# A change to a kernel

A Trainium2 kernel in raw Bass. Each change is traced through the code before it is run; then its result is given, and at the end why.

## The inputs

From the reference program:

~~~python
D_MODEL = 1024
BATCH = 1
SEQ = 1024
DEPTH = 1
MEM_LEN = 256
EXPAND = 2
D_MIX = EXPAND * D_MODEL
GLA_HEADS = 4
GLA_HEAD_K = 128
GLA_HEAD_V = 256
GLA_KEY_WIDTH = GLA_HEADS * GLA_HEAD_K
GLA_VAL_WIDTH = GLA_HEADS * GLA_HEAD_V
GLA_LOWRANK = 16
GLA_GATE_TAU = 16.0
HGRN_HEADS = 4
HGRN_HEAD_DIM = 128
HGRN_WIDTH = HGRN_HEADS * HGRN_HEAD_DIM
LB_FLOOR = 1e-30
XATTN_HEADS = 4
XATTN_HEAD_DIM = 128
XATTN_WIDTH = XATTN_HEADS * XATTN_HEAD_DIM
SPLIT_SIZES = (GLA_KEY_WIDTH, GLA_KEY_WIDTH, GLA_VAL_WIDTH, GLA_LOWRANK,
               HGRN_WIDTH, HGRN_WIDTH, HGRN_WIDTH,
               XATTN_WIDTH,
               D_MIX)
D_IN_PROJ = 6160
CHUNK = 16
NORM_EPS = 1e-6
PLE_DIM = 256
CHUNK_2 = 128
A_GROUPS = 8
A_GROUP_DIM = D_MODEL // A_GROUPS
A_WIDTH = A_GROUPS * A_GROUP_DIM
B_HEADS = 8
B_QK_DIM = 64
B_V_DIM = 2 * B_QK_DIM
B_QK_WIDTH = B_HEADS * 2 * B_QK_DIM
B_WIDTH = B_HEADS * B_V_DIM
Q_BLOCK = 128
ROPE_THETA = 10000.0
LN_EPS = 1e-5
RMS_EPS = 1e-5
def setup_inputs(seed=0):
    out = dict(first_inputs(seed))
    for name, value in second_inputs(seed + 1).items():
        if name != "x":
            out[name + "_2"] = value
    return out
def setup_inputs(seed=0):
    import zlib
    import numpy as np
    out = dict(_drawn_inputs(seed))
    spreads = {}
    factors = {'gla_b_gate': 3.449,
     'a_ln_g_2': 35.718,
     'a_ln_b_2': 64.0,
     'a_b_s_2': 8.0,
     'b_lam_q1_2': 3.693,
     'b_lam_k1_2': 8.0,
     'b_lam_q2_2': 64.0,
     'b_lam_k2_2': 64.0,
     'b_subln_g_2': 8.0}
    for name, (base, spread) in spreads.items():
        noise = np.random.default_rng([zlib.crc32(name.encode()), seed]).standard_normal(out[name].shape)
        drawn = base * np.exp(spread * noise) if base else spread * noise
        out[name] = __import__('jax').numpy.asarray(drawn.astype(out[name].dtype))
    for name, factor in factors.items():
        out[name] = (out[name] * factor).astype(out[name].dtype)
    return out
~~~

## The kernel

This version passes the check below. Parts that the changes do not touch are left out, as marked.

~~~python
from contextlib import ExitStack
import concourse.bass as bass
import concourse.mybir as mybir
import numpy as np
F32 = mybir.dt.float32
F32R = mybir.dt.float32r
I32 = mybir.dt.int32
ACT = mybir.ActivationFunctionType
ALU = mybir.AluOpType
AX = mybir.AxisListType
P = 128
TOK = 1024
D = 1024
KT = D // P
NT = TOK // P
HALF = 512
CB = 256
SLOTS = 4
MEM = 256
MT = MEM // P
# ... lines 21 to 23 left out
TAU = 16.0
HEADS = 4
LEVELS = 7
CH = HALF // P
UNIT = 2 * P
UNITS = TOK // UNIT
FIRST = 4
BLK = P // 2
KINDS = LEVELS + 1
# ... lines 33 to 47 left out
NORM, MEMN, GLAB, HLB, GLAN, HGN, XAN, SUBG, E1, E2, ROOT = 0, 8, 16, 20, 24, 26, 27, 28, 29, 30, 31
def build(nc, I, out):
    def dram(name, shape):
        return nc.dram_tensor(name, shape, F32, kind="Internal").ap()
    feat1 = dram("feat1", [ROWS1, TOK])
    tok1 = dram("tok1", [TOK, 1536])
    logg = dram("logg", [8 * P, TOK])
# ... lines 55 to 64 left out
    with ctx:
        def sb(name, shape, dt=F32, where=ctx):
            return where.enter_context(nc.sbuf_tensor(name, shape, dt))
# ... lines 68 to 71 left out
        cols = sb("cols", [P, 32])
        lbc = sb("lbc", [P, 8, HEADS])
        lst = sb("lst", [P, NT, 16])
        small = sb("small", [P, 64])
        at_hi = sb("at_hi", [P, KT, TOK], F32R)
        at_lo = sb("at_lo", [P, KT, TOK], F32R)
        w_raw = sb("w_raw", [P, 2, KT, CB])
        w_hi = [sb(f"w_hi{b}", [P, KT, CB], F32R) for b in range(2)]
        w_lo = [sb(f"w_lo{b}", [P, KT, CB], F32R) for b in range(2)]
        stage = sb("stage", [P, SLOTS, HALF])
        fill = sb("fill", [P, 2, TOK])
        fill_slots = [fill[:, 0, :], fill[:, 1, :]] + [stage[:, n:n + 2, :].rearrange("p a n -> p (a n)") for n in (0, 2)]
        with ExitStack() as own:
            x0 = sb("x0", [P, NT, D], F32, own)
            mem_in = sb("mem_in", [P, MT, D], F32, own)
            mem_t = sb("mem_t", [P, KT, MEM], F32, own)
            w_mem = sb("w_mem", [P, 2, KT, CB], F32, own)
            mkT = sb("mkT", [P, HEADS, MEM], F32, own)
            mv = sb("mv", [P, MT, HEADS * P], F32, own)
        with ExitStack() as own:
            gl_raw = sb("gl_raw", [P, KT, P], F32, own)
            gl_hi = sb("gl_hi", [P, KT, P], F32R, own)
# ... lines 94 to 111 stand in the diff
            rkT = sb("rec_kT", [P, 2, P], F32, own)
            ron = sb("rec_on", [P, 2, 2 * P], F32, own)
            rjunk = sb("rec_junk", [P, 2 * P], F32, own)
            rmx = sb("rec_mx", [P, 2, HALF], F32, own)
            rfill, rM = fill[:, 0, :], fill[:, 1, 0:KINDS * BLK].rearrange("p (l n) -> p l n", n=BLK)
        with ExitStack() as own:
            X = sb("X", [P, NT, D], F32, own)
            with ExitStack() as part:
                bc = sb("bc", [P, 2, D], F32, part)
                xj = sb("xj", [P, D], F32, part)
                branch = sb("branch", [P, KT, TOK], F32, part)
            with ExitStack() as part:
                cmk = sb("ca_mk", [P, HEADS, MEM], F32, part)
                cmv = sb("ca_mv", [P, MT, HEADS * P], F32, part)
                cq = sb("ca_q", [P, 2, TOK], F32, part)
# ... lines 127 to 137 left out
        with ExitStack() as own:
            sv = sb("sm_v", [P, 2, D], F32, own)
            su = sb("sm_u", [P, 2, 8, P], F32, own)
            sz = sb("sm_z", [P, 2, 8, P], F32, own)
            sws = sb("sm_ws", [P, 8, P], F32, own)
            sbs = sb("sm_bs", [P, 8, P], F32, own)
            sgb = sb("sm_gb", [P, 2, D], F32, own)
            swm = sb("sm_wmask", [P, P], F32, own)
            sst = sb("sm_stats", [P, 2, 6], F32, own)
# ... lines 147 to 171 left out
        ps_a = bank(2, 2)
        ps_b = bank(4, 2)
        ps_6, ps_7 = bank(6)[:, 0, :], bank(7)[:, 0, :]
        ps_fill = [ps_a[:, 0, :], ps_a[:, 1, :], ps_b[:, 0, :], ps_b[:, 1, :]]
# ... lines 176 to 183 left out
        w_loaded = [sem("w_loaded0"), sem("w_loaded1")]
        w_high = sem("w_high")
# ... lines 186 to 192 left out
        fill_hi = sem("fill_hi")
        fill_lo = sem("fill_lo")
# ... lines 195 to 206 left out
        def root(pool, to, of, eps, sem_, between):
            shape = list(of.shape)
            pool.tensor_tensor(to, of, cols[:, eps:eps + 1].broadcast_to(shape), ALU.add).then_inc(sem_, 1)
            pool.wait_ge(sem_, between)
            pool.tensor_tensor(to, to, cols[:, ROOT:ROOT + 1].broadcast_to(shape), ALU.pow).then_inc(sem_, 1)
# ... lines 212 to 228 left out
        gemm1 = [
# ... lines 230 to 249 left out
        def gemm_sp(sp, segs):
            with sp.Fori(segs[0].first // 2 + 1, min((segs[-1].first + segs[-1].n) // 2 + 1, TOTAL_BLOCKS // 2)) as pair:
                load_pair(sp, pair)
# ... lines 253 to 256 left out
        def low_of(pool, segs):
            with pool.Fori(segs[0].first // 2 + 1, min((segs[-1].first + segs[-1].n) // 2 + 1, TOTAL_BLOCKS // 2)) as it:
                for b in range(2):
                    split_low(pool, it, b)
# ... lines 261 to 265 left out
        def gemm_part(pe, s, it, b, i, part, filled=None):
# ... lines 267 to 326 left out
        class Beside:
            def __init__(self, h0, h1, segs, shares):
                self.h0, self.h1, self.segs = h0, h1, alternate(segs, h0) if len(segs) > 1 or h0 else segs
                self.parts = len(segs) * 8 * PARTS
                self.cuts = [round(self.parts * sum(shares[:n]) / sum(shares)) for n in range(len(shares) + 1)]
            def products(self, pe, it, slot, filled=None):
                for n in range(self.cuts[slot], self.cuts[slot + 1]):
                    pair, b, i, part = n // (8 * PARTS), n // (4 * PARTS) % 2, n // PARTS % 4, n % PARTS
                    gemm_part(pe, self.segs[pair], it, b, i, part, filled if n < 4 * PARTS else None)
            def tiles(self, slot):
                return range(self.cuts[slot] // PARTS, self.cuts[slot + 1] // PARTS)
            def results(self, act, it, slot):
                for n in self.tiles(slot):
                    s, b, i = self.segs[n // 8], n // 4 % 2, n % 4
                    if s.func is not None:
                        evacuate(act, s, it, b, i)
                    if i == 3:
                        split_high(act, s, it, b)
            def sums(self, dve, it, slot):
                for n in self.tiles(slot):
                    sum_tile(dve, self.segs[n // 8], it, n // 4 % 2, n % 4)
            def lows(self, pool, it, slot):
                for n in self.tiles(slot):
                    if n % 4 == 3:
                        split_low(pool, it * len(self.segs) + (self.segs[0].g0 // 2 + n // 8 + 1), n // 4 % 2)
            def weights(self, sp, it):
                for n in range(len(self.segs)):
                    load_pair(sp, it * len(self.segs) + (self.segs[0].g0 // 2 + n + 1))
        beside_cross = Beside(0, HEADS // 2, gemm_out[0], [2, 2, 2, 2] * 4)
        SLOT_SHARES = [6] + sum([[1.5 + 0.25 * qb, 1.5] for qb in range(NT)], []) + [3]
        beside_attention = (
            Beside(0, 2, [Segment(4, "T", ACT.Copy, tok2, VA), Segment(4, "F", ACT.Copy, feat2, UA)], SLOT_SHARES),
            Beside(2, 4, [Segment(4, "F", ACT.Copy, feat2, ZA), Segment(4, "T", ACT.Copy, tok2, PG)], SLOT_SHARES),
# ... lines 360 to 366 stand in the diff
        def sum_tile(dve, s, it, b, i):
            dve.wait_ge(tile_done, it * 8 + (4 * (s.g0 + b) + i + 9))
            x = X[:, 2 * i:2 * i + 2, bass.ds(it * (2 * CB) + (s.at0 + b * CB), CB)]
            nc.vector.tensor_tensor(x, ps_gemm[i % 2].rearrange("p (t n) -> p t n", t=2), x, ALU.add).then_inc(tile_out, 1)
# ... lines 371 to 376 left out
        def all_stored(eng, segs):
            for n in range(SLOTS):
                eng.wait_ge(stored[n], 16 * (segs[-1].u_end + 1))
# ... lines 380 to 382 left out
        memw_ld = [sem("memw_ld0"), sem("memw_ld1")]
        mem_st = sem("mem_st")
        scaled, mem_tp, mem_ev, mem_prod, mem_out = (
            sem(n) for n in ("scaled", "mem_tp", "mem_ev", "mem_prod", "mem_out"))
        def p0_sp(sp):
# ... lines 388 to 401 stand in the diff
                             I["w_mem"][(n + 2) * P:(n + 3) * P, :]).then_inc(memw_ld[n], 16)
            sp.wait_ge(mem_out, 8)
            sp.dma_start(mk_dram, mkT[:].rearrange("p h m -> p (h m)")).then_inc(mem_st, 16)
            sp.dma_start(mv_dram, mv[:].rearrange("p t n -> p (t n)")).then_inc(mem_st, 16)
            sp.wait_ge(mem_st, 32)
        def p0_act(act):
            junk = stage[:].rearrange("p (a b) n -> p a (b n)", a=2)
            for t in range(MT + NT):
                act.wait_ge(mem_ld if t < MT else part_in[(t - MT) // 2], 16)
                if t >= 2:
                    act.wait_ge(ss_done, t - 1)
                nc.scalar.activation(junk[:, t % 2], mem_in[:, t, :] if t < MT else x0[:, t - MT, :], ACT.Square,
                                     scale=D ** -0.5, accum_out=small[:, t:t + 1]).then_inc(ss_done, 1)
            act.wait_ge(consts_in, 48)
            for k in range(KT):
# ... lines 417 to 435 stand in the diff
                    to, of = mkT[:, n, :], ps_6 if n % 2 == 0 else ps_7
                else:
# ... lines 438 to 449 stand in the diff
            for k in range(KT):
                if k >= 4:
                    pe.wait_ge(mem_ev, k - 3)
                for t in range(MT):
                    last = nc.tensor.transpose(ps_fill[k % 4][:, t * P:(t + 1) * P],
# ... lines 455 to 460 stand in the diff
                if n >= 2:
                    pe.wait_ge(mem_out, n - 1)
                o = (ps_6 if n % 2 == 0 else ps_7)[:, 0:MEM]
                for k in range(KT):
                    half = slice((n % 2) * P, (n % 2 + 1) * P)
                    a, b = ((w_mem[:, blk % 2, k, half], mem_t[:, k, :]) if n < 4 else
# ... lines 467 to 473 stand in the diff
                if k == 0:
                    pe.wait_ge(ready, before + CH * (h + 1))
                if n0 + n >= 4:
                    pe.wait_ge(fill_lo, n0 + n - 3)
                for j in range(CH):
                    last = nc.tensor.transpose(ps_fill[n % 4][:, j * P:(j + 1) * P],
                                               x[:, CH * h + j, k * P:(k + 1) * P], ident[:])
                last.then_inc(fill_tp, 1)
        def p0_pool(pool):
            pool.wait_ge(consts_in, 48)
            for t in range(MT + NT):
                pool.wait_ge(ss_done, t + 1)
                root(pool, small[:, 16 + t:17 + t], small[:, t:t + 1], E1, rs_done, 2 * t + 1)
            for b in range(2):
                pool.wait_ge(w_high, b + 1)
                pool.tensor_tensor(w_lo[b][:], w_raw[:, b, :, :], w_hi[b][:].bitcast(F32),
                                   ALU.subtract).then_inc(w_split, 1)
        gl_ld, gl_high, gl_low, gl_prod, gl_out = (sem(n) for n in ("gl_ld", "gl_high", "gl_low", "gl_prod", "gl_out"))
        z_prod, z_in, g_act, g_dve, g_st = (sem(n) for n in ("z_prod", "z_in", "g_act", "g_dve", "g_st"))
# ... lines 493 to 495 left out
        def p1_sp(sp):
            sp.dma_start(gl_raw[:].rearrange("p k n -> p (k n)"), I["w_glr"]).then_inc(gl_ld, 16)
            sp.dma_start(w_up[:], I["w_up"]).then_inc(gl_ld, 16)
# ... lines 499 to 505 stand in the diff
            pe.wait_ge(gl_low, 1)
            for h in range(2):
                for k in range(KT):
                    ah, al = [x[:, k, h * HALF:(h + 1) * HALF] for x in (at_hi, at_lo)]
# ... lines 510 to 513 left out
            for n in (1, 3):
                gemm_pe(pe, gemm1[max(n - 1, 1):n + 1])
                low_rank_gates(pe, n - 1)
                low_rank_gates(pe, n)
            gemm_pe(pe, gemm1[4:])
# ... lines 519 to 527 left out
        def p1_act(act):
            act.wait_ge(gl_ld, 32)
            nc.scalar.activation(gl_hi[:], gl_raw[:], ACT.Copy).then_inc(gl_high, 1)
            act.wait_ge(lb_dve, 1)
            nc.scalar.activation(lbc[:, 1, :], lbc[:, 0, :], ACT.Exp).then_inc(lb_act, 1)
# ... lines 533 to 535 left out
            nc.scalar.activation(lbc[:, 4, :], lbc[:, 3, :], ACT.Ln).then_inc(lb_act, 1)
            nc.scalar.activation(lbc[:, 5, :], lbc[:, 2, :], ACT.Ln, bias=1.0, scale=-1.0).then_inc(lb_act, 1)
            gemm_act(act, gemm1[:1])
            for h in range(2):
                act.wait_ge(gl_prod, h + 1)
                nc.scalar.activation(glrT[:, h * HALF:(h + 1) * HALF], ps_b[0:16, h, :], ACT.Copy).then_inc(gl_out, 1)
            for n in (1, 3):
                heads = (n - 1, n)
                gemm_act(act, gemm1[n:n + 1])
                for h in heads:
                    act.wait_ge(z_prod, h + 1)
                    if h >= 2:
                        act.wait_ge(g_dve, h + 1)
                    nc.scalar.activation(lz[:, h % 2, :], (ps_a, ps_b)[h % 2][:].rearrange("p a n -> p (a n)"),
                                         ACT.Identity, bias=cols[:, GLAB + h:GLAB + h + 1]).then_inc(z_in, 1)
                gemm_act(act, gemm1[n + 1:n + 2])
# ... lines 552 to 572 stand in the diff
                evacuate(act, s, it, 0, 2)
                evacuate(act, s, it, 0, 3)
                split_high(act, s, it, 0)
                evacuate(act, s, it, 1, 0)
                act.wait_ge(g_dve, it * 8 + (d + 5))
                nc.scalar.activation(k, k, ACT.Exp).then_inc(g_act, 1)
                nc.scalar.activation(e, e, ACT.Exp).then_inc(g_act, 1)
                evacuate(act, s, it, 1, 1)
                act.wait_ge(g_act, it * 5 + (a + 4))
                nc.scalar.activation(e, e, ACT.Ln, bias=1.0).then_inc(g_act, 1)
                evacuate(act, s, it, 1, 2)
# ... lines 584 to 590 stand in the diff
        def p1_dve(dve):
            dve.wait_ge(gl_high, 1)
            nc.vector.tensor_tensor(gl_lo[:], gl_raw[:], gl_hi[:].bitcast(F32), ALU.subtract).then_inc(gl_low, 1)
            hl = cols[:, HLB:HLB + HEADS]
            nc.vector.tensor_tensor(lbc[:, 0, :], hl, hl, ALU.subtract).then_inc(lb_dve, 1)
# ... lines 596 to 598 left out
            link(dve, nc.vector.tensor_tensor(lbc[:, 2, :], lbc[:, 1, :], lbc[:, 1, :], ALU.subtract))
# ... lines 600 to 602 left out
            link(dve, nc.vector.tensor_tensor(lbc[:, 5, :], lbc[:, 5, :], lbc[:, 4, :], ALU.subtract))
            link(dve, nc.vector.tensor_scalar(lbc[:, 6, :], lbc[:, 2, :], -1.0, 1.0, ALU.mult, ALU.add))
            for n in range(2):
                for h in range(2):
                    z = lz[:, h, :]
# ... lines 608 to 626 stand in the diff
                dve.wait_ge(g_dve, it * 8 + (d + 2))
                dve.wait_ge(k_st, it * 16 + 16)
                nc.vector.tensor_tensor(k, t, z, ALU.subtract).then_inc(g_dve, 1)
                dve.wait_ge(g_dve, it * 8 + (d + 3))
                nc.vector.tensor_scalar(z, t, diff, None, ALU.add).then_inc(g_dve, 1)
                dve.wait_ge(g_dve, it * 8 + (d + 4))
                nc.vector.scalar_tensor_tensor(e, z, -1.0, z, ALU.mult, ALU.min).then_inc(g_dve, 1)
                dve.wait_ge(g_dve, it * 8 + (d + 5))
                nc.vector.tensor_scalar(z, z, 0.0, None, ALU.max).then_inc(g_dve, 1)
                dve.wait_ge(g_dve, it * 8 + (d + 6))
                dve.wait_ge(g_st, it * 16 + 16 * HEADS)
                dve.wait_ge(g_act, it * 5 + (a + 5))
                nc.vector.scalar_tensor_tensor(g, z, floor, e, ALU.add, ALU.add).then_inc(g_dve, 1)
                nc.vector.tensor_scalar(k, k, rest, None, ALU.mult).then_inc(g_dve, 1)
        r_const, r_in_g = sem("r_const"), sem("r_in_g")
# ... lines 642 to 660 left out
        gla = Mixer(2, 1.0 / TAU, feat1[Q1:, :], feat1[K1:, :], 0)
# ... lines 662 to 672 left out
        def load_gates(sp, head, h):
            sp.dma_start(rb[:, half(h)], logg[bass.ds(row_of(sp, head), P), half(h)]).then_inc(r_in_b[h], 16)
        def load_qk(sp, row, mixer, h):
            for to, of in ((rq, mixer.q), (rk, mixer.k)):
                sp.dma_start(to[:, half(h)], of[bass.ds(row, P), half(h)]).then_inc(r_in_qk[h], 16)
        def load_values(sp, head, mixer, h):
            w = mixer.nv * P
            col = head * w + mixer.at if isinstance(head, int) else sp.snap(head * w + mixer.at)
            sp.dma_start(rv[:, CH * h:CH * (h + 1), 0:w], tok1[half(h), bass.ds(col, w)].rearrange("(t p) n -> p t n", p=P)
                         ).then_inc(r_in_v[h], 16)
        def mixed(sp, head, mixer):
            w = mixer.nv * P
            return bass.ds(head * w + mixer.at if isinstance(head, int) else sp.snap(head * w + mixer.at), w)
        def load_gate(sp, head, mixer, h):
            rows = mixed(sp, head, mixer)
            sp.dma_start(rgt[:, 0:mixer.nv, :], feat1[GATE:GATE + 2 * D, half(h)][rows, :].rearrange("(v p) n -> p v n", p=P)
                         ).then_inc(r_in_g, 16)
# ... lines 690 to 703 stand in the diff
            every_head(sp, head_sp)
            sp.wait_ge(r_st, 16 * (2 * 2 * HEADS + 1))
        def head_sp(sp, head, mixer, after):
            if mixer is hgrn:
                fill_gla(sp, head, 0)
            if after:
# ... lines 710 to 713 left out
                load_qk(sp, row, after, 0)
# ... lines 715 to 737 left out
        def fill_gla(sp, head, p):
            row = 2 * (head - HEADS) * P + p * P if isinstance(head, int) else sp.snap(head * (2 * P) - 2 * HEADS * P + p * P)
            sp.wait_ge(r_st, 16 * (2 * HEADS + 1))
            sp.wait_ge(fill_lo, head * 2 + (FILL_OF + p))
            sp.dma_start(rfill, mixT[bass.ds(row, P), :]).then_inc(r_fill, 16)
        def fill_gla_high(act, head, p):
            act.wait_ge(r_fill, head * 32 + (16 * p + 16 - 32 * HEADS))
# ... lines 745 to 761 left out
        def exponents(dve, head, mixer, u, part):
            here = unit_tokens(u)
            if part == 0:
                dve.wait_ge(r_in_b[u // 2], head * 16 + 16)
                nc.vector.tensor_tensor_scan(rb[:, here], reset[:], rb[:, here], 0.0, ALU.mult, ALU.add).then_inc(r_b, 1)
                dve.wait_ge(r_b, head * 4 + (u + 1))
                dve.wait_ge(r_o, head * 8 + (2 * u + 2))
            for j in part_levels(part):
                s = P >> (j + 1)
                d1, d2 = block_halves(rZ[:, u, j, :], s)
                b1, b2 = block_halves(rb[:, here], s)
                mid = b1[:, :, s - 1:s].broadcast_to([P, UNIT // (2 * s), s])
                nc.vector.tensor_tensor(d1, mid, b1, ALU.subtract)
                last = nc.vector.tensor_tensor(d2, b2, mid, ALU.subtract)
            if part == 1:
                b3 = rb[:, here].rearrange("p (c n) -> p c n", n=P)
                last = nc.vector.tensor_tensor(rZ[:, u, KS, :].rearrange("p (c n) -> p c n", n=P),
                                               b3[:, :, P - 1:P].broadcast_to([P, 2, P]), b3, ALU.subtract)
            last.then_inc(r_D, 1)
            if part == 1:
                dve.wait_ge(r_in_qk[u // 2], head * 32 + 32)
                dve.wait_ge(r_E, head * 16 + (4 * u + 2))
                nc.vector.tensor_tensor(rZ[:, u, QS, :], rZ[:, u, QS, :], rq[:, here], ALU.mult).then_inc(r_Q, 1)
        def decays(act, head, mixer, u, part):
            here = unit_tokens(u)
            act.wait_ge(r_D, head * 8 + (2 * u + part + 1))
            z = rZ[:, u, 0:FIRST, :] if part == 0 else rZ[:, u, FIRST:KS + 1, :]
            nc.scalar.activation(z, z, ACT.Exp, scale=mixer.scale).then_inc(r_E, 1)
            if part == 0:
                nc.scalar.activation(rZ[:, u, QS, :], rb[:, here], ACT.Exp, scale=mixer.scale).then_inc(r_E, 1)
                ends = rb[:, here].rearrange("p (c n) -> p c n", n=P)[:, :, P - 1]
                act.wait_ge(r_S, head * 7 + min(2 * u + 2, 7))
                nc.scalar.activation(rdec[:, 2 * u:2 * u + 2], ends, ACT.Exp, scale=mixer.scale).then_inc(r_E, 1)
        def operands(pool, head, mixer, u, part):
            here = unit_tokens(u)
            if part == 0:
                pool.wait_ge(r_in_qk[u // 2], head * 32 + 32)
            pool.wait_ge(r_E, head * 16 + (4 * u + (1, 4)[part]))
            for j in part_levels(part):
                s = P >> (j + 1)
                z1, z2 = block_halves(rZ[:, u, j, :], s)
                k1, _ = block_halves(rk[:, here], s)
                _, q2 = block_halves(rq[:, here], s)
                pool.tensor_tensor(z1, z1, k1, ALU.mult)
                last = pool.tensor_tensor(z2, z2, q2, ALU.mult)
            if part == 1:
# ... lines 808 to 815 stand in the diff
                if after or c + 3 < 2 * UNITS:
                    operands(pool, *ahead(head, mixer, after, c + 3))
# ... lines 818 to 826 stand in the diff
            every_head(dve, head_dve_rec)
        def head_dve_rec(dve, head, mixer, after):
            w = mixer.nv * P
            for c in range(NT):
                then = (head, c + 1) if c < NT - 1 else (head + 1, 0) if after else None
                if after or c + 4 < 2 * UNITS:
                    exponents(dve, *ahead(head, mixer, after, c + 4))
# ... lines 834 to 840 left out
                if c < NT - 1:
# ... lines 842 to 845 left out
                    else:
                        nc.vector.scalar_tensor_tensor(rS[:, 0:w], rS[:, 0:w], rdec[:, c:c + 1], ps_6[:, 0:w],
                                                       ALU.mult, ALU.add).then_inc(r_S, 1)
# ... lines 849 to 857 left out
        def rec_sum(dve, head, c):
            dve.wait_ge(r_M, head * 8 + (c + 3))
            nc.vector.tensor_reduce(rC[:], rM[:, 0:LEVELS].rearrange("p l n -> p n l"), AX.X, ALU.add).then_inc(r_C, 1)
        def rec_place(dve, head, c):
            dve.wait_ge(r_C, head * 8 + (c + 1))
            dve.wait_ge(r_o, head * 8 + (c - 1 + 8))
            nc.vector.tensor_scalar(rsc[:, c % 2, 0:BLK], rC[:], upper[:, 0:1], None, ALU.mult)
            nc.vector.scalar_tensor_tensor(rsc[:, c % 2, BLK:P], rC[:], upper[:, 1:2], rM[:, LEVELS, :], ALU.mult,
                                           ALU.add).then_inc(r_R, 1)
        def gated(dve, head, mixer, c):
# ... lines 868 to 872 left out
            for v in range(mixer.nv):
                n = GLAN + v if mixer is gla else HGN
                last = nc.vector.scalar_tensor_tensor(rmx[:, v, tok], ps_7[:, v * P:(v + 1) * P], cols[:, n:n + 1],
# ... lines 876 to 883 stand in the diff
            w = mixer.nv * P
            for c in range(NT):
                if c + 1 < NT - 1:
# ... lines 887 to 892 left out
                nc.scalar.activation(rjunk[:, 0:w], r_banks[c % 2][:, 0:w], ACT.Square, scale=w ** -0.5,
                                     accum_out=small[:, c:c + 1]).then_inc(r_ss, 1)
                if after or c + 4 < 2 * UNITS:
                    decays(act, *ahead(head, mixer, after, c + 4))
# ... lines 897 to 899 left out
        def normed(act, head, mixer, c):
# ... lines 901 to 903 left out
            nc.scalar.activation(ron[:, c % 2, 0:w], r_banks[c % 2][:, 0:w], ACT.Copy,
                                 scale=small[:, 8 + c:9 + c]).then_inc(r_on, 1)
        def rec_keys(act, head, c):
            act.wait_ge(r_kt, head * 7 + (c + 1))
            act.wait_ge(r_kv, head * 7 + (max(c - 1, 0) + 1))
            nc.scalar.activation(rkT[:, c % 2, :], ps_b[:, 0, 0:P], ACT.Copy).then_inc(r_kTe, 1)
# ... lines 910 to 972 left out
        XSCALE = P ** -0.5
# ... lines 974 to 1031 left out
        def p3_act(act):
            with act.Fori(0, PAIRS) as it:
                for j, hf, n in halves():
                    beside_cross.results(act, it, 4 * n)
                    act.wait_ge(c_nm, it * 4 + (n + 1))
                    for b in range(CH):
                        nc.scalar.activation(cp[:, b, :], ps_a[:, b // 2, (b % 2) * MEM:(b % 2 + 1) * MEM], ACT.Exp,
                                             bias=small[:, 4 + b:5 + b], scale=XSCALE,
# ... lines 1040 to 1190 left out
        DSCALE = DK ** -0.5
# ... lines 1192 to 1370 left out
        def attention_exp(act, it, qb):
            act.wait_ge(d_a, it * 8 + (qb + 1))
            for m, ps in enumerate((ps_a, ps_b)):
                act.wait_ge(d_nm, it * 16 + (2 * qb + m + 1))
                n = (qb + 1) * P
                nc.scalar.activation(dp[:, m, 0:n], ps[:].rearrange("p a n -> p (a n)")[:, 0:n], ACT.Exp,
                                     bias=small[:, 2 + m:3 + m], scale=DSCALE,
# ... lines 1378 to 1433 left out
        s_const, s_in_v, s_in_u = sem("s_const"), [sem("s_in_v0"), sem("s_in_v1")], [sem("s_in_u0"), sem("s_in_u1")]
        s_ws, s_vn, s_st1, s_rs, s_f = (sem(n) for n in ("s_ws", "s_vn", "s_st1", "s_rs", "s_f"))
        s_p = credited("s_p", "pe", 2)
        s_y = credited("s_y", "dve", 2)
        LOOP = NT // 4
        def p7_sp(sp):
            for to, of in ((sws[:].rearrange("p g n -> p (g n)"), I["ws"]), (swm[:], I["wmask"]),
                           (sbs[:].rearrange("p g n -> p (g n)"), I["bs"].partition_broadcast(P)),
                           (sgb[:, 0, :], I["a_ln_g"].partition_broadcast(P)),
                           (sgb[:, 1, :], I["a_ln_b"].partition_broadcast(P))):
                sp.dma_start(to, of).then_inc(s_const, 16)
            with sp.Fori(0, LOOP) as it:
                for j in range(4):
                    n = it * 4 + j
                    row = sp.snap(it * (4 * P) + j * P)
                    sp.wait_ge(s_p, n + 1)
                    sp.wait_ge(s_y, n + 1)
                    sp.dma_start(sv[:, j % 2, :], tok2[bass.ds(row, P), VA:VA + D]).then_inc(s_in_v[j % 2], 16)
                    for to, at in ((su, UA), (sz, ZA)):
                        sp.dma_start(to[:, j % 2], feat2[at:at + D, bass.ds(row, P)].rearrange("(g p) n -> p g n", p=P)
                                     ).then_inc(s_in_u[j % 2], 16)
                    if j == 1:
# ... lines 1456 to 1507 stand in the diff
                nc.vector.tensor_tensor(at_lo[:, k, :], branch[:, k, :], at_hi[:, k, :].bitcast(F32),
                                        ALU.subtract).then_inc(fill_lo, 1)
        def p7_pe(pe):
            with pe.Fori(0, LOOP) as it:
                for j in range(4):
# ... lines 1513 to 1519 stand in the diff
                                                sws[:, g, :], start=True, stop=True)
                    last.then_inc(s_p, 1)
        m_in = [sem("m_in0"), sem("m_in1")]
        e_in = [sem("e_in0"), sem("e_in1")]
# ... lines 1524 to 1529 left out
        def p9_sp(sp):
            sp.dma_start(pT[:], I["pT"].rearrange("(k p) n -> p k n", p=P)).then_inc(e_in_p, 16)
            with sp.Fori(0, 2) as it:
# ... lines 1533 to 1537 left out
                for n in range(8):
# ... lines 1539 to 1541 left out
                    for to, of in ((mga, feat2[GA:GA + D, tok]), (mgb, feat2[GB:GB + D, tok]), (mpb, prodB[:, tok])):
                        sp.dma_start(to[:, n % 2, :], of[bass.ds(row, P), :]).then_inc(m_in[n % 2], 16)
                    t = slice(n * P, (n + 1) * P)
                    sp.wait_ge(e_out, it * 8 + (n + 1))
                    sp.dma_start(peg[:, n % 2, :], tok2[t, PG:PG + D][:, bass.ds(half_col, HALF)]).then_inc(e_in[n % 2], 16)
                    sp.dma_start(X[:, n, bass.ds(half_col, HALF)], x2_dram[t, bass.ds(half_col, HALF)]).then_inc(e_in[n % 2], 16)
            sp.wait_ge(fill_lo, FILLED3 + 3 * KT)
            for n, of in enumerate(("ln_g", "ln_b")):
                sp.dma_start(bc[:, n, :], I[of].partition_broadcast(P)).then_inc(bc_in, 16)
# ... lines 1551 to 1555 left out
        def p9_pe(pe):
            pe.wait_ge(s_y, NT + 2)
# ... lines 1558 to 1572 left out
        def p9_act(act):
# ... lines 1574 to 1588 left out
            for t in range(NT):
                act.wait_ge(l_nb, t + 1)
                nc.scalar.activation(X[:, t, :], X[:, t, :], ACT.Identity, scale=lst[:, t, 2:3],
                                     bias=lst[:, t, 3:4]).then_inc(l_x, 1)
# ... lines 1593 to 1648 left out
        def last_shift(pool, t):
            pool.wait_ge(l_g, t + 1)
            pool.tensor_tensor(X[:, t, :], X[:, t, :], bc[:, 1, :], ALU.add).then_inc(l_out, 1)
        block = ctx.enter_context(nc.Block())
        @block.sync
        def _(sp):
# ... lines 1655 to 1665 left out
            all_stored(sp, gemm2)
            phase_end(sp, 5)
            p8_sp(sp)
            all_stored(sp, beside_attention[-1].segs)
# ... lines 1670 to 1672 left out
            all_stored(sp, gemm_b)
            sp.wait_ge(s_y, NT + 2)
            p9_sp(sp)
        @block.gpsimd
        def _(pool):
# ... lines 1678 to 1684 stand in the diff
            p3_pool(pool)
            p4_pool(pool)
            phase_end(pool, 4)
# ... lines 1688 to 1762 left out
def kernel(**inputs):
# ... lines 1764 to 1804 left out
    feed, I = {}, {}
    for name, v in arrays.items():
        v = np.ascontiguousarray(v)
        feed[f"in_{name}"] = v
        I[name] = nc.dram_tensor(f"in_{name}", v.shape, mybir.dt.from_np(v.dtype), kind="ExternalInput").ap()
# ... lines 1810 to 1813 left out
~~~

## The check

Each version is built for the chip and then run in the instruction-level simulator with its race detector on. The run must end, and the outputs must be finite and agree with the reference within bounds. A version can fail by a data race, a semaphore race, a deadlock, NaN or inf, wrong values, a read of memory that it has not written, or a refusal by the build. The simulator fills memory that was never written with NaN and refuses most reads of bytes that still belong to an earlier tile.

## Change 1, to the kernel above

~~~diff
--- before.py
+++ after.py
@@ -94,18 +94,19 @@
             gl_lo = sb("gl_lo", [P, KT, P], F32R, own)
             glrT = sb("glrT", [16, TOK], F32, own)
             w_up = sb("w_up", [16, HEADS * P], F32, own)
-            lz, lt, le, lg = [sb(f"gate_{n}", [P, 2, TOK], F32, own) for n in ("z", "t", "e", "g")]
+            lz = sb("gate_z", [P, 2, TOK], F32, own)
+            lt, le, lg = zip(*[[sb(f"gate_{n}{m}", [P, TOK], F32, own) for n in ("t", "e", "g")] for m in (1, 0)][::-1])
             lk = sb("gate_k", [P, TOK], F32, own)
             lf = sb("gate_f", [P, HEADS, TOK], F32, own)
         with ExitStack() as own:
             rq, rk, rb = [sb(f"rec_{n}", [P, TOK], F32, own) for n in ("q", "k", "b")]
+            reset = sb("reset", [P, UNIT], F32, own)
+            lmask = sb("lmask", [P, KINDS, BLK], F32, own)
+            upper = sb("upper", [P, 2], F32, own)
             rZ = sb("rec_z", [P, UNITS, LEVELS + 2, UNIT], F32, own)
             rv = sb("rec_v", [P, NT, 2 * P], F32, own)
             rgt = sb("rec_gate", [P, 2, HALF], F32, own)
-            lmask = sb("lmask", [P, KINDS, BLK], F32, own)
-            upper = sb("upper", [P, 2], F32, own)
             rC = sb("rec_sums", [P, BLK], F32, own)
-            reset = sb("reset", [P, UNIT], F32, own)
             rS = sb("rec_state", [P, 2 * P], F32, own)
             rdec = sb("rec_dec", [P, NT], F32, own)
             rsc = sb("rec_scores", [P, 2, P], F32, own)
@@ -360,7 +361,7 @@
             Beside(4, 8, [Segment(8, "F", ACT.Copy, feat2, GA)], SLOT_SHARES),
         )
         gemm_b = [Segment(4, "F", ACT.Copy, prodB, 0)]
-        beside_mixing = Beside(0, NT // 4, gemm_b, [1] * 4)
+        beside_mixing = Beside(0, NT // 4, gemm_b, [12, 7, 7, 6])
         gemm_a = [Segment(4, "F", None, None, 0)]
         gemm_last = [Segment(2, "T", None, None, c) for c in (0, 2 * CB)]
         assert Segment.g == TOTAL_BLOCKS
@@ -388,14 +389,14 @@
             sp.dma_start(mem_in[:], I["mem"].rearrange("(t p) d -> p t d", p=P)).then_inc(mem_ld, 16)
             for to, of in ((ident, "ident"), (cols, "cols"), (causal, "causal")):
                 sp.dma_start(to[:], I[of]).then_inc(consts_in, 16)
-            for n in range(2):
-                sp.dma_start(w_mem[:, n, :, :].rearrange("p k n -> p (k n)"),
-                             I["w_mem"][n * P:(n + 1) * P, :]).then_inc(memw_ld[n], 16)
             for t in range(0, NT, 2):
                 sp.dma_start(x0[:, t:t + 2, :], I["x"][t * P:(t + 2) * P, :].rearrange("(t p) d -> p t d", p=P)
                              ).then_inc(part_in[t // 2], 16)
             with sp.Fori(0, 1) as pair:
                 load_pair(sp, pair)
+            for n in range(2):
+                sp.dma_start(w_mem[:, n, :, :].rearrange("p k n -> p (k n)"),
+                             I["w_mem"][n * P:(n + 1) * P, :]).then_inc(memw_ld[n], 16)
             for n in range(2):
                 sp.wait_ge(mem_prod, 2 * n + 2)
                 sp.dma_start(w_mem[:, n, :, :].rearrange("p k n -> p (k n)"),
@@ -417,19 +418,25 @@
                 act.wait_ge(mem_tp, k + 1)
                 nc.scalar.activation(mem_t[:, k, :], ps_fill[k % 4][:, 0:MEM], ACT.Copy,
                                      scale=cols[:, MEMN + k:MEMN + k + 1]).then_inc(mem_ev, 1)
+            for b in range(2):
+                act.wait_ge(w_loaded[b], 16)
+                nc.scalar.activation(w_hi[b][:], w_raw[:, b, :, :], ACT.Copy).then_inc(w_high, 1)
             for n in range(2 * KT):
                 act.wait_ge(fill_tp, n + 1)
                 nc.scalar.activation(at_hi[:, n % KT, n // KT * HALF:(n // KT + 1) * HALF], ps_fill[n % 4], ACT.Copy,
                                      scale=cols[:, NORM + n % KT:NORM + n % KT + 1]).then_inc(fill_hi, 1)
-            for b in range(2):
-                act.wait_ge(w_loaded[b], 16)
-                nc.scalar.activation(w_hi[b][:], w_raw[:, b, :, :], ACT.Copy).then_inc(w_high, 1)
         def p0_dve(dve):
             for t in range(MT + NT):
                 dve.wait_ge(rs_done, 2 * t + 2)
                 rs = small[:, 16 + t:17 + t]
                 x = mem_in[:, t, :] if t < MT else x0[:, t - MT, :]
                 nc.vector.tensor_scalar(x, x, rs, None, ALU.mult).then_inc(scaled, 1)
+            for n in range(2 * KT):
+                k, h = n % KT, n // KT
+                dve.wait_ge(fill_hi, n + 1)
+                nc.vector.scalar_tensor_tensor(
+                    at_lo[:, k, h * HALF:(h + 1) * HALF], ps_fill[n % 4], cols[:, NORM + k:NORM + k + 1],
+                    at_hi[:, k, h * HALF:(h + 1) * HALF].bitcast(F32), ALU.mult, ALU.subtract).then_inc(fill_lo, 1)
             for n in range(8):
                 dve.wait_ge(mem_prod, n + 1)
                 if n < 4:
@@ -438,12 +445,6 @@
                     blk, t = (n - 4) // 2, n % 2
                     to, of = mv[:, t, blk * CB:(blk + 1) * CB], ps_6 if n % 2 == 0 else ps_7
                 nc.vector.tensor_copy(to, of[:, 0:MEM]).then_inc(mem_out, 1)
-            for n in range(2 * KT):
-                k, h = n % KT, n // KT
-                dve.wait_ge(fill_hi, n + 1)
-                nc.vector.scalar_tensor_tensor(
-                    at_lo[:, k, h * HALF:(h + 1) * HALF], ps_fill[n % 4], cols[:, NORM + k:NORM + k + 1],
-                    at_hi[:, k, h * HALF:(h + 1) * HALF].bitcast(F32), ALU.mult, ALU.subtract).then_inc(fill_lo, 1)
         def p0_pe(pe):
             pe.wait_ge(consts_in, 48)
             pe.wait_ge(scaled, MT)
@@ -455,6 +456,7 @@
                                                mem_in[:, t, k * P:(k + 1) * P], ident[:])
                 last.then_inc(mem_tp, 1)
             pe.wait_ge(mem_ev, KT)
+            fill_transposes(pe, x0, 0, scaled, MT)
             for n in range(8):
                 blk = n // 2
                 pe.wait_ge(memw_ld[blk % 2], 16 * (blk // 2 + 1))
@@ -467,7 +469,6 @@
                             (mem_t[:, k, half], w_mem[:, blk % 2, k, :]))
                     last = nc.tensor.matmul(o, a, b, start=(k == 0), stop=(k == KT - 1))
                 last.then_inc(mem_prod, 1)
-            fill_transposes(pe, x0, 0, scaled, MT)
         def fill_transposes(pe, x, n0, ready, before):
             for n in range(2 * KT):
                 k, h = n % KT, n // KT
@@ -499,7 +500,10 @@
             gemm_sp(sp, gemm1[:4])
             all_stored(sp, gemm1[:1])
             sp.dma_start(lf[:], feat1[HF:HF + HEADS * P, :].rearrange("(h p) n -> p h n", p=P)).then_inc(hf_ld, 16)
-            gemm_sp(sp, gemm1[4:])
+            gemm_sp(sp, gemm1[4:5])
+            all_stored(sp, gemm1[:4])
+            first_sp(sp)
+            gemm_sp(sp, gemm1[5:])
             all_stored(sp, gemm1)
         def p1_pe(pe):
             gemm_pe(pe, gemm1[:1], lambda k, h: h * KT + k)
@@ -552,21 +556,22 @@
                 d = 2 * (n - 1)
                 for h in heads:
                     act.wait_ge(g_dve, d + h % 2 + 1)
-                    nc.scalar.activation(le[:, h % 2, :], lt[:, h % 2, :], ACT.Exp).then_inc(g_act, 1)
+                    nc.scalar.activation(le[h % 2][:], lt[h % 2][:], ACT.Exp).then_inc(g_act, 1)
                 for h in heads:
                     act.wait_ge(g_act, d + h % 2 + 1)
-                    nc.scalar.activation(le[:, h % 2, :], le[:, h % 2, :], ACT.Ln, bias=1.0).then_inc(g_act, 1)
+                    nc.scalar.activation(le[h % 2][:], le[h % 2][:], ACT.Ln, bias=1.0).then_inc(g_act, 1)
                 for h in heads:
                     act.wait_ge(g_dve, d + h % 2 + 3)
-                    act.dma_start(logg[h * P:(h + 1) * P, :], lg[:, h % 2, :]).then_inc(g_st, 16)
+                    act.dma_start(logg[h * P:(h + 1) * P, :], lg[h % 2][:]).then_inc(g_st, 16)
             gemm_act(act, gemm1[5:6])
+            first_act(act)
             s = gemm1[6]
             with act.Fori(0, HEADS) as it:
                 a, d = 2 * HEADS, 2 * HEADS
-                e, k = le[:, 0, :], lk[:]
+                e, k = le[0][:], lk[:]
                 evacuate(act, s, it, 0, 0)
                 act.wait_ge(g_dve, it * 8 + (d + 1))
-                nc.scalar.activation(e, lt[:, 0, :], ACT.Exp).then_inc(g_act, 1)
+                nc.scalar.activation(e, lt[0][:], ACT.Exp).then_inc(g_act, 1)
                 evacuate(act, s, it, 0, 1)
                 act.wait_ge(g_act, it * 5 + (a + 1))
                 nc.scalar.activation(e, e, ACT.Ln, bias=1.0).then_inc(g_act, 1)
@@ -584,7 +589,7 @@
                 evacuate(act, s, it, 1, 3)
                 split_high(act, s, it, 1)
                 act.wait_ge(g_dve, it * 8 + (d + 8))
-                act.dma_start(logg[HEADS * P:2 * HEADS * P, :][bass.ds(it * P, P), :], lg[:, 0, :]).then_inc(g_st, 16)
+                act.dma_start(logg[HEADS * P:2 * HEADS * P, :][bass.ds(it * P, P), :], lg[0][:]).then_inc(g_st, 16)
                 act.dma_start(hgk[HEADS * P:2 * HEADS * P, :][bass.ds(it * P, P), :], k).then_inc(k_st, 16)
             act.wait_ge(g_st, 16 * 2 * HEADS)
             act.wait_ge(k_st, 16 * (HEADS + 1))
@@ -608,19 +613,20 @@
                     dve.wait_ge(z_in, 2 * n + h + 1)
                     if n:
                         dve.wait_ge(g_act, 4)
-                    nc.vector.scalar_tensor_tensor(lt[:, h, :], z, -1.0, z, ALU.mult, ALU.min).then_inc(g_dve, 1)
+                    nc.vector.scalar_tensor_tensor(lt[h][:], z, -1.0, z, ALU.mult, ALU.min).then_inc(g_dve, 1)
                 for h in range(2):
                     dve.wait_ge(g_act, 4 * n + h + 3)
                     if n:
                         dve.wait_ge(g_st, 32)
-                    nc.vector.scalar_tensor_tensor(lg[:, h, :], lz[:, h, :], 0.0, le[:, h, :], ALU.min,
+                    nc.vector.scalar_tensor_tensor(lg[h][:], lz[:, h, :], 0.0, le[h][:], ALU.min,
                                                    ALU.subtract).then_inc(g_dve, 1)
+            first_dve(dve)
             dve.wait_ge(hf_ld, 16)
             with dve.Fori(0, HEADS) as it:
                 a, d = 2 * HEADS, 2 * HEADS
                 floor, diff, rest = [lbc[:, n, bass.ds(it, 1)] for n in (4, 5, 6)]
                 z = lf[:, bass.ds(it, 1), :].rearrange("p o n -> p (o n)")
-                t, e, g, k = lt[:, 0, :], le[:, 0, :], lg[:, 0, :], lk[:]
+                t, e, g, k = lt[0][:], le[0][:], lg[0][:], lk[:]
                 nc.vector.scalar_tensor_tensor(t, z, -1.0, z, ALU.mult, ALU.min).then_inc(g_dve, 1)
                 dve.wait_ge(g_act, it * 5 + (a + 2))
                 nc.vector.scalar_tensor_tensor(t, z, 0.0, e, ALU.min, ALU.subtract).then_inc(g_dve, 1)
@@ -690,14 +696,26 @@
         def store_mixed(sp, head, mixer, h):
             rows = mixed(sp, head, mixer)
             sp.dma_start(mixT[:, half(h)][rows, :].rearrange("(v p) n -> p v n", p=P), rmx[:, 0:mixer.nv, :]).then_inc(r_st, 16)
-        def p2_sp(sp):
+        def first_sp(sp):
+            sp.wait_ge(g_st, 16 * HEADS)
             load_gates(sp, 0, 0)
             sp.dma_start(reset[:], I["reset"].partition_broadcast(P)).then_inc(r_const, 16)
             load_qk(sp, 0, gla, 0)
             load_gates(sp, 0, 1)
+            load_qk(sp, 0, gla, 1)
             sp.dma_start(lmask[:].rearrange("p l n -> p (l n)"), I["lmask"]).then_inc(r_const, 16)
             sp.dma_start(upper[:], I["upper"]).then_inc(r_const, 16)
-            load_qk(sp, 0, gla, 1)
+        def first_dve(dve):
+            dve.wait_ge(r_const, 48)
+            for n in range(4):
+                exponents(dve, 0, gla, n // 2, n % 2)
+        def first_act(act):
+            for n in range(4):
+                decays(act, 0, gla, n // 2, n % 2)
+        def first_pool(pool):
+            for n in range(3):
+                operands(pool, 0, gla, n // 2, n % 2)
+        def p2_sp(sp):
             load_values(sp, 0, gla, 0)
             load_values(sp, 0, gla, 1)
             load_gate(sp, 0, gla, 0)
@@ -808,8 +826,6 @@
                 last = pool.tensor_tensor(rZ[:, u, KS, :], rZ[:, u, KS, :], rk[:, here], ALU.mult)
             last.then_inc(r_Z, 1)
         def p2_pool(pool):
-            for n in range(3):
-                operands(pool, 0, gla, n // 2, n % 2)
             every_head(pool, head_pool_rec)
         def head_pool_rec(pool, head, mixer, after):
             for c in range(NT):
@@ -818,9 +834,6 @@
                 pool.wait_ge(r_ss, head * 8 + (c + 1))
                 root(pool, small[:, 8 + c:9 + c], small[:, c:c + 1], E1, r_rs, head * 16 + (2 * c + 1))
         def p2_dve(dve):
-            dve.wait_ge(r_const, 48)
-            for n in range(4):
-                exponents(dve, 0, gla, n // 2, n % 2)
             rec_mask(dve, 0, 0)
             rec_sum(dve, 0, 0)
             rec_place(dve, 0, 0)
@@ -876,8 +889,6 @@
                                                       rgt[:, v, tok], ALU.mult, ALU.mult)
             last.then_inc(r_mx, 1)
         def p2_act(act):
-            for n in range(4):
-                decays(act, 0, gla, n // 2, n % 2)
             rec_keys(act, 0, 0)
             every_head(act, head_act_rec)
         def head_act_rec(act, head, mixer, after):
@@ -1456,52 +1467,66 @@
                         beside_mixing.weights(sp, it)
         def p7_act(act):
             with act.Fori(0, LOOP) as it:
+                branch_functions(act, it, 0)
                 for j in range(4):
-                    v, u, z = sv[:, j % 2, :], su[:, j % 2], sz[:, j % 2]
-                    act.wait_ge(s_in_u[j % 2], it * 64 + 32 * (j // 2 + 1))
-                    nc.scalar.activation(z, z, ACT.Silu).then_inc(s_f, 1)
-                    nc.scalar.activation(u, u, ACT.Gelu).then_inc(s_f, 1)
-                    act.wait_ge(s_in_v[j % 2], it * 32 + 16 * (j // 2 + 1))
-                    nc.scalar.activation(v, v, ACT.Gelu).then_inc(s_f, 1)
+                    if j < 3:
+                        branch_functions(act, it, j + 1)
                     beside_mixing.results(act, it, j)
             all_products(act, gemm_b)
             for k in range(KT):
                 act.wait_ge(s_y, NT + 2)
                 nc.scalar.activation(at_hi[:, k, :], branch[:, k, :], ACT.Copy).then_inc(fill_hi, 1)
+        def branch_functions(act, it, j):
+            v, u, z = sv[:, j % 2, :], su[:, j % 2], sz[:, j % 2]
+            act.wait_ge(s_in_u[j % 2], it * 64 + 32 * (j // 2 + 1))
+            nc.scalar.activation(z, z, ACT.Silu).then_inc(s_f, 1)
+            nc.scalar.activation(u, u, ACT.Gelu).then_inc(s_f, 1)
+            act.wait_ge(s_in_v[j % 2], it * 32 + 16 * (j // 2 + 1))
+            nc.scalar.activation(v, v, ACT.Gelu).then_inc(s_f, 1)
         def p7_pool(pool):
+            def deviation(it, j):
+                pool.wait_ge(s_st1, it * 16 + (4 * j + 2))
+                root(pool, small[:, 2:3], small[:, 1:2], E2, s_rs, it * 8 + (2 * j + 1))
             with pool.Fori(0, LOOP) as it:
+                deviation(it, 0)
                 for j in range(4):
-                    pool.wait_ge(s_st1, it * 16 + (4 * j + 2))
-                    root(pool, small[:, 2:3], small[:, 1:2], E2, s_rs, it * 8 + (2 * j + 1))
+                    if j < 3:
+                        deviation(it, j + 1)
                     beside_mixing.lows(pool, it, j)
+        NORMED, MIXED = (1, 2, 4, 6), (3, 5, 7, 8)
         def p7_dve(dve):
             dve.wait_ge(s_const, 80)
             for g in range(8):
                 last = nc.vector.tensor_tensor(sws[:, g, :], sws[:, g, :], swm[:], ALU.mult)
             last.then_inc(s_ws, 1)
             with dve.Fori(0, LOOP) as it:
+                branch_norm(dve, it, 0)
                 for j in range(4):
-                    v = sv[:, j % 2, :]
-                    y = branch[:, :, bass.ds(it * (4 * P) + j * P, P)]
-                    dve.wait_ge(s_f, it * 12 + (3 * j + 3))
-                    for n in range(2):
-                        last = nc.vector.bn_stats(sst[:, n, :], v[:, n * HALF:(n + 1) * HALF])
-                    last.then_inc(s_st1, 1)
-                    dve.wait_ge(s_st1, it * 16 + (4 * j + 1))
-                    nc.vector.tensor_tensor(su[:, j % 2], su[:, j % 2], sz[:, j % 2], ALU.mult)
-                    nc.vector.bn_aggr(small[:, 0:2], sst[:].rearrange("p a n -> p (a n)")).then_inc(s_st1, 1)
-                    dve.wait_ge(s_rs, it * 8 + (2 * j + 2))
-                    nc.vector.tensor_scalar(v, v, small[:, 0:1], small[:, 2:3], ALU.subtract, ALU.mult).then_inc(s_st1, 1)
-                    dve.wait_ge(s_st1, it * 16 + (4 * j + 3))
-                    nc.vector.tensor_tensor(v, v, sgb[:, 0, :], ALU.mult).then_inc(s_st1, 1)
-                    dve.wait_ge(s_st1, it * 16 + (4 * j + 4))
-                    nc.vector.tensor_tensor(v, v, sgb[:, 1, :], ALU.add).then_inc(s_vn, 1)
-                    dve.wait_ge(s_p, it * 4 + (j + 3))
-                    nc.vector.tensor_tensor(y, ps_a[:].rearrange("p a (g n) -> p (a g) n", n=P), sbs[:],
-                                            ALU.add).then_inc(s_vn, 1)
-                    dve.wait_ge(s_vn, it * 8 + (2 * j + 2))
-                    nc.vector.tensor_tensor(y, y, su[:, j % 2], ALU.mult).then_inc(s_y, 1)
+                    if j < 3:
+                        branch_norm(dve, it, j + 1)
+                    branch_mixed(dve, it, j)
             branch_low(dve, FILLED3 + KT)
+        def branch_norm(dve, it, j):
+            v = sv[:, j % 2, :]
+            dve.wait_ge(s_f, it * 12 + (3 * j + 3))
+            for n in range(2):
+                last = nc.vector.bn_stats(sst[:, n, :], v[:, n * HALF:(n + 1) * HALF])
+            last.then_inc(s_st1, 1)
+            dve.wait_ge(s_st1, it * 16 + (4 * j + 1))
+            nc.vector.tensor_tensor(su[:, j % 2], su[:, j % 2], sz[:, j % 2], ALU.mult)
+            nc.vector.bn_aggr(small[:, 0:2], sst[:].rearrange("p a n -> p (a n)")).then_inc(s_st1, 1)
+            dve.wait_ge(s_rs, it * 8 + (2 * j + 2))
+            nc.vector.tensor_scalar(v, v, small[:, 0:1], small[:, 2:3], ALU.subtract, ALU.mult).then_inc(s_st1, 1)
+            dve.wait_ge(s_st1, it * 16 + (4 * j + 3))
+            nc.vector.tensor_tensor(v, v, sgb[:, 0, :], ALU.mult).then_inc(s_st1, 1)
+            dve.wait_ge(s_st1, it * 16 + (4 * j + 4))
+            nc.vector.tensor_tensor(v, v, sgb[:, 1, :], ALU.add).then_inc(s_vn, 1)
+        def branch_mixed(dve, it, j):
+            y = branch[:, :, bass.ds(it * (4 * P) + j * P, P)]
+            dve.wait_ge(s_p, it * 4 + (j + 3))
+            nc.vector.tensor_tensor(y, ps_a[:].rearrange("p a (g n) -> p (a g) n", n=P), sbs[:], ALU.add).then_inc(s_vn, 1)
+            dve.wait_ge(s_vn, it * 8 + MIXED[j])
+            nc.vector.tensor_tensor(y, y, su[:, j % 2], ALU.mult).then_inc(s_y, 1)
         def branch_low(dve, before):
             for k in range(KT):
                 dve.wait_ge(fill_hi, before + k + 1)
@@ -1513,7 +1538,7 @@
                     beside_mixing.products(pe, it, j, lambda k, h: FILLED3 + k)
                     if j == 0:
                         pe.wait_ge(s_ws, 1)
-                    pe.wait_ge(s_vn, it * 8 + (2 * j + 1))
+                    pe.wait_ge(s_vn, it * 8 + NORMED[j])
                     pe.wait_ge(s_y, it * 4 + (j + 2))
                     for g in range(8):
                         last = nc.tensor.matmul(ps_a[:, g // 4, (g % 4) * P:(g % 4 + 1) * P], sv[:, j % 2, g * P:(g + 1) * P],
@@ -1678,7 +1703,9 @@
             give_credits(pool, "pool")
             p0_pool(pool)
             phase_end(pool, 1)
-            low_of(pool, gemm1)
+            low_of(pool, gemm1[:6])
+            first_pool(pool)
+            low_of(pool, gemm1[6:])
             phase_end(pool, 2)
             p2_pool(pool)
             phase_end(pool, 3)
~~~

### Trace

1. The hunks, in order.
 - Allocation: `lt, le, lg` become six [P, TOK] tensors, those with suffix 1 below those with suffix 0. `reset`, `lmask` and `upper` move in front of `rZ`. `rdec` keeps its place after `rS`.
 - `beside_mixing`: shares become [12, 7, 7, 6].
 - Phase 0: `w_mem` loads go after the x and weight loads. Weight highs precede the `at_hi` fills. DVE's `at_lo` fills and PE's transposes precede the memory products.
 - Phase 1 SP: `gemm_sp(sp, gemm1[4:])` is cut, with `all_stored(gemm1[:4])` and `first_sp` between.
 - Phase 1 ACT and DVE: the gate tensors are renamed, and `first_act` and `first_dve` are added.
 - Phase 2: the starting loads, exponents, decays and operands move into `first_*`. Semaphores they raise are r_in_b, r_in_qk, r_const, r_b, r_D, r_E, r_Q, r_Z.
 - Phase 7: branch work is pipelined by one j. `NORMED` and `MIXED` index s_vn.
 - Pool: `first_pool` goes between two `low_of` calls.

2. Gate names. The comprehension allocates t1, e1, g1, t0, e0, g0. `[::-1]` gives [[t0,e0,g0],[t1,e1,g1]] and zip gives lt=(t0,t1), le=(e0,e1), lg=(g0,g1). `lt[h]` is head slot h, as before.

3. Byte offsets of the phase 1 stack, from the common base that each sibling `own` stack returns to: gl_raw 0, gl_hi 4096, gl_lo 8192, glrT 12288 (16 partitions still reserve the bytes), w_up 16384, lz 18432, t1 26624, e1 30720, g1 34816, t0 38912, e0 43008, g0 47104, lk 51200, lf 55296 to 71680.

4. The same for the rec stack: rq 0, rk 4096, rb 8192, reset 12288, lmask 13312, upper 15360, rZ 15368. rZ has 4 units of 9·256·4 = 9216 bytes and ends at 52232. Then rv 52232, rgt 60424, rC 64520, rS 64776, rdec 65800 to 65832. Padding of `upper` to 32 bytes would shift the later ones by 24.

5. Do the early loads hit live gate data? rq, rk, rb, reset, lmask and upper end at 15368, over gl_raw, gl_hi, gl_lo and glrT. `sp.wait_ge(g_st, 16 * HEADS)` is 64, the four gate stores, which follow the last low-rank gate. Their readers are done.

6. Does rZ hit live data? `first_dve` uses u = 0 and 1 only, bytes 15368 to 33800: w_up, lz, t1, and part of e1. The Fori over HEADS uses t0, e0, g0, lk and lf, from 38912 up. DVE comes behind r_in_b, which comes behind g_st = 64. This closes, and it is evidently why the suffix-1 tensors were put lower.

7. What else do the moved functions write? `decays` with part 0 has `nc.scalar.activation(rdec[:, 2 * u:2 * u + 2], ends, ACT.Exp, ...)`. `first_act` runs it for n = 0 (u=0) and n = 2 (u=1), so rdec[:, 0:4], bytes 65800 to 65816, are written in phase 1. lf head 2 is 55296 + 8192 = 63488 to 67584. The offset inside is 2312 bytes, so tokens 578 to 581 of lf head 2 on all partitions (584 to 587 with padding). Either way rdec lies inside lf.

8. Is lf live then? SP issues `sp.dma_start(lf[:], feat1[HF:...]...).then_inc(hf_ld, 16)` before `first_sp`. DVE reads it in the Fori, `z = lf[:, bass.ds(it, 1), :]`, after `dve.wait_ge(hf_ld, 16)`, which stands behind `first_dve(dve)`. So lf is live while `first_act` writes.

9. Is the lf load ordered against the ACT write? ACT's waits in `decays` are r_D and r_S. r_D comes from DVE `exponents`, which waited on r_const, r_in_b, r_o, r_b, r_in_qk and r_E. None is hf_ld. SP waits on w_split, stored and g_st between the lf DMA and the loads; none counts the lf load. That load and those of rb run from one queue, but the Trainium skill's DMA page says completion is not FIFO per issuing engine. So no wait on hf_ld orders the DMA's write to lf bytes and ACT's write to rdec. In the preceding version the rdec write came in phase 2, behind phase end.

10. What would the values be? If the load lands first, DVE at it = 2 takes exp(...) numbers for the forget logits at four tokens, and then changes z in place with `nc.vector.tensor_scalar(z, t, diff, ...)`. If ACT writes first, the load overwrites rdec[:, 0:4], read later by the state update. Both give wrong numbers, so the access conflict is real in every outcome.

11. Could an omitted line order them? Lines 533 to 535 of p1_act sit in the lower-bound logs, before `gemm_act(act, gemm1[:1])`. A wait on hf_ld there would block ACT before the results that lf's load needs are stored. Lines 596 to 602 in p1_dve are in the lbc chain. The printed code around `first_act` and `first_dve` has no such wait.

12. Waits of the moved code. r_o at 2u+2 (2 and 4) and r_S at 2 and 4 must come from starting credits, whose counts are left out. They were needed before any phase 2 matmul in the old order too: exponents for u=1 preceded every rec step. If they are given at block start, as `give_credits(pool, "pool")` is, they hold in phase 1.

13. SP progress: g_st = 64 needs ACT's stores after `gemm_act(act, gemm1[n + 1:n + 2])` with n=3, so gemm1[4] weights, all but the first pair loaded by `gemm_sp(sp, gemm1[4:5])`. No cycle appears.

14. Phase 7 counts. DVE order is norm0, norm1, mixed0, norm2, mixed1, norm3, mixed2, mixed3. s_vn rises to 1, 2, 3, 4, 5, 6, 7, 8. NORMED (1,2,4,6) and MIXED (3,5,7,8) match. norm2 needs the load of row 2, which needs s_p ≥ 3 and s_y ≥ 3, met by product 0 and mixed0, both ahead. ACT's functions for j=2 follow results 0. Pool's deviation(j+1) waits on s_st1 4j+6, behind the read of small[:, 2:3] at 4j+3. This closes.

15. Phase 0. PE's `fill_transposes` follows `mem_ev` = KT, so ps_fill is evacuated. The w_mem reload waits on mem_prod, and PE waits on memw_ld. ACT's early w_loaded wait depends on SP and on Pool's starting credit. This closes.

16. Weighing. The one fault found is ACT's early rdec write inside lf (steps 7 to 9). The race detector should report it before outputs are compared. Should it take DMAs of one queue as ordered, the corrupted logits or decays would show up as wrong values. The forecast is a data race, with wrong values as the alternative.

Verdict before the run: it fails with a data race (chance of passing: 6 in 100).

### Result

The version read memory that it had not written, or went out of bounds.

~~~text
RuntimeError: Attempt to read data for sbuf tensor gate_f (id: 40) accessed memory that's potentially conflicting with
  - rec_dec (line 67, 
~~~

## Trying a fix

Steps 7 to 9 found this fault. The message's `gate_f` is `lf` and its `rec_dec` is `rdec`: id 40 belongs to `gate_f`, line 67 is where the helper `sb` allocates, and the text is cut there. `rdec` must leave bytes 65800 to 65832, and a place before `rZ` is free by then.

~~~diff
--- before.py
+++ after.py
@@ -104,4 +104,5 @@
             lmask = sb("lmask", [P, KINDS, BLK], F32, own)
             upper = sb("upper", [P, 2], F32, own)
+            rdec = sb("rec_dec", [P, NT], F32, own)
             rZ = sb("rec_z", [P, UNITS, LEVELS + 2, UNIT], F32, own)
             rv = sb("rec_v", [P, NT, 2 * P], F32, own)
@@ -109,5 +110,4 @@
             rC = sb("rec_sums", [P, BLK], F32, own)
             rS = sb("rec_state", [P, 2 * P], F32, own)
-            rdec = sb("rec_dec", [P, NT], F32, own)
             rsc = sb("rec_scores", [P, 2, P], F32, own)
             rkT = sb("rec_kT", [P, 2, P], F32, own)
~~~

`rdec` then takes bytes 15368 to 15400, over `glrT`, whose readers finish before `g_st` reaches 64. `rZ` moves up 32 bytes, and its units 0 and 1 end at 33832, below `t0` at 38912, even with padding. The total stays the same apart from padding. The early writes then miss every live gate tensor. What remains is a second fault behind this one, in left-out credits or in the reordered phases 0 and 7, whose printed counts close. Chance of passing: 85 in 100.

The patched version passed the check.

The run confirms that moving `rdec` ends the refused read and that no further fault stops the check; the patched version was not run on a chip. The patch cures the fault: the bytes no longer overlap. It adds no wait and keeps every early load and `first_*` call. "`rdec` must leave bytes 65800 to 65832" is too strong: `lf` and other gate tensors could move instead.

## Why change 1 failed

The rule that decides is in the check's text: most reads are refused when their bytes now belong to another tensor. `first_act` takes over part of `lf` for `rdec`, and DVE then reads `lf` as its old owner. By it = 2 DVE has waited for `g_act` increments that ACT makes after `first_act`. Before the change the phase end kept the two tensors' uses apart.

A chip would be harmed (not run). If the `lf` load lands first, head 2 would read decays as logits, and the in-place writes to `z` would then spoil `rdec`.

The trace in hindsight. Steps 7 and 8 reach the cause. Step 16 goes wrong: "The race detector should report it before outputs are compared", with wrong values as the only alternative. It assumed a race report without testing the check's own rule, which "refuses most reads of bytes that still belong to an earlier tile".

The printed waits show how certain that read is. `r_E` gets three increments for u = 0, part 0, the third being the `rdec` write. DVE's `exponents` for u = 1, part 1 waits for 4·1 + 2 = 6, so the write of `rdec[:, 0:2]` precedes DVE's Fori. Step 9 is right that no wait on `hf_ld` orders the landing of the `lf` load against the write, but the run reported no race there.

Step 6 also omits the tail of `glrT`, 15368 to 16384, from what `rZ` covers; the `g_st` wait of step 5 closes it. In the patched version `rdec` lies in that tail, and the same wait covers it.

To carry over. When work moves into an earlier phase whose buffers share bytes with its own, place every tensor the moved functions write, down to small ones such as `rdec`, against what is still live. If the old owner reads those bytes after the write, weigh the checker's ownership rule ahead of a race report.
